# Final embedding stage split into a three-block pass and a one-block pass, with background expert work carried into the first, and its PSUM and SBUF buffers re-planned

A Trainium2 kernel in Tile, reviewed for correctness before it was run.

## The reference

~~~python
import jax, jax.numpy as jnp
from jax import lax
import numpy as np
D_MODEL = 2048
BATCH = 1
SEQ = 512
DEPTH = 1
HEAD_DIM = 128
N_Q_HEADS = 8
N_KV_HEADS = 2
Q_GROUP = N_Q_HEADS // N_KV_HEADS
ATTN_W = N_Q_HEADS * HEAD_DIM
KV_W = N_KV_HEADS * HEAD_DIM
Q_BLOCK = 128
ROPE_AXIS_DIM = HEAD_DIM // 2
ROPE_THETA = 10000.0
GRID_W = 64
CONV_W = D_MODEL // 2
CONV_K = 3
OFF_Q = 0
OFF_K = OFF_Q + ATTN_W
OFF_V = OFF_K + KV_W
OFF_CH = OFF_V + KV_W
OFF_CB = OFF_CH + CONV_W
OFF_CC = OFF_CB + CONV_W
OFF_GA = OFF_CC + CONV_W
OFF_GC = OFF_GA + D_MODEL
W_IN = OFF_GC + D_MODEL
PEER_HEADS = 8
PEER_N_KEYS = 128
PEER_N_EXPERTS = PEER_N_KEYS * PEER_N_KEYS
PEER_DK = 256
PEER_HALF = PEER_DK // 2
PEER_TOPK = 16
PEER_CHUNK = 128
PLE_DIM = 256
EPS = 1e-6
kernel_name = 'hybrid_gqa_shortconv_peer_encoder_block'
def rms_norm(x, g):
    xf = x.astype(jnp.float32)
    y = xf * lax.rsqrt(jnp.mean(xf * xf, axis=-1, keepdims=True) + EPS)
    return (y * g.astype(jnp.float32)).astype(x.dtype)
def axial_rope_tables(S):
    rows = S // GRID_W
    row = jnp.repeat(jnp.arange(rows, dtype=jnp.int32), GRID_W, total_repeat_length=S)
    col = jnp.tile(jnp.arange(GRID_W, dtype=jnp.int32), rows)
    inv = ROPE_THETA ** (-jnp.arange(0, ROPE_AXIS_DIM, 2, dtype=jnp.float32) / ROPE_AXIS_DIM)
    ang_r = row.astype(jnp.float32)[:, None] * inv[None, :]
    ang_c = col.astype(jnp.float32)[:, None] * inv[None, :]
    ang = jnp.concatenate([ang_r, ang_r, ang_c, ang_c], axis=-1)
    return jnp.cos(ang), jnp.sin(ang)
def apply_rope(x, cos, sin):
    xf = x.astype(jnp.float32)
    xs = xf.reshape(*x.shape[:-1], 2, 2, ROPE_AXIS_DIM // 2)
    rot = jnp.stack([-xs[..., 1, :], xs[..., 0, :]], axis=-2).reshape(x.shape)
    return (xf * cos[None, :, None, :] + rot * sin[None, :, None, :]).astype(x.dtype)
def block_attention(q, k, v):
    B, S = q.shape[0], q.shape[1]
    nblk = S // Q_BLOCK
    qb = q.reshape(B, nblk, Q_BLOCK, N_KV_HEADS, Q_GROUP, HEAD_DIM).transpose(1, 0, 3, 4, 2, 5)
    kt = k.transpose(0, 2, 1, 3)
    vt = v.transpose(0, 2, 1, 3)
    scale = HEAD_DIM ** -0.5
    def one_block(qblk):
        s = jnp.einsum('bkgqd,bksd->bkgqs', qblk, kt).astype(jnp.float32) * scale
        pr = jax.nn.softmax(s, axis=-1).astype(vt.dtype)
        return jnp.einsum('bkgqs,bksd->bkgqd', pr, vt)
    o = lax.map(one_block, qb)
    return o.transpose(1, 0, 4, 2, 3, 5).reshape(B, S, ATTN_W)
def short_conv(u, w):
    return lax.conv_general_dilated(
        u, w[:, None, :].astype(u.dtype), window_strides=(1,), padding=((1, 1),),
        dimension_numbers=('NWC', 'WIO', 'NWC'), feature_group_count=u.shape[-1])
def peer(h, w_q, sub_keys, u, v):
    B, S, D = h.shape
    T = B * S
    hc = h.reshape(T // PEER_CHUNK, PEER_CHUNK, D)
    def one_chunk(xc):
        q = (xc @ w_q).reshape(PEER_CHUNK, PEER_HEADS, 2, PEER_HALF)
        s = jnp.einsum('thpc,hpnc->thpn', q, sub_keys).astype(jnp.float32)
        sv, si = lax.top_k(s, PEER_TOPK)
        cand = (sv[:, :, 0, :, None] + sv[:, :, 1, None, :]).reshape(PEER_CHUNK, PEER_HEADS, PEER_TOPK * PEER_TOPK)
        cidx = (si[:, :, 0, :, None] * PEER_N_KEYS + si[:, :, 1, None, :]).reshape(PEER_CHUNK, PEER_HEADS, PEER_TOPK * PEER_TOPK)
        tv, tpos = lax.top_k(cand, PEER_TOPK)
        eidx = jnp.take_along_axis(cidx, tpos, axis=-1)
        gate = jax.nn.softmax(tv, axis=-1).astype(xc.dtype)
        a = jnp.einsum('td,thkd->thk', xc, u[eidx])
        hid = jax.nn.gelu(a, approximate=False) * gate
        return jnp.einsum('thk,thkd->td', hid, v[eidx])
    return lax.map(one_chunk, hc).reshape(B, S, D)
def setup_inputs(seed: int = 0) -> dict:
    key = jax.random.key(seed)
    ks = jax.random.split(key, 20)
    f32 = jnp.float32
    nrm = lambda k, shape, s: jax.random.normal(k, shape, f32) * s
    gain = lambda k, shape: 1.0 + 0.05 * jax.random.normal(k, shape, f32)
    return {
        'x': nrm(ks[0], (BATCH, SEQ, D_MODEL), 1.0),
        'p': nrm(ks[1], (DEPTH, BATCH, SEQ, PLE_DIM), 1.0),
        'g_mix': gain(ks[2], (DEPTH, D_MODEL)),
        'w_in': nrm(ks[3], (DEPTH, D_MODEL, W_IN), D_MODEL ** -0.5),
        'g_q': gain(ks[4], (DEPTH, HEAD_DIM)),
        'g_k': gain(ks[5], (DEPTH, HEAD_DIM)),
        'conv_w': nrm(ks[6], (DEPTH, CONV_K, CONV_W), CONV_K ** -0.5),
        'w_attn_out': nrm(ks[7], (DEPTH, ATTN_W, D_MODEL), ATTN_W ** -0.5),
        'w_conv_out': nrm(ks[8], (DEPTH, CONV_W, D_MODEL), CONV_W ** -0.5),
        'w_out': nrm(ks[9], (DEPTH, D_MODEL, D_MODEL), D_MODEL ** -0.5),
        'g_ffn': gain(ks[10], (DEPTH, D_MODEL)),
        'w_peer_q': nrm(ks[11], (DEPTH, D_MODEL, PEER_HEADS * PEER_DK), D_MODEL ** -0.5),
        'peer_sub_keys': nrm(ks[12], (DEPTH, PEER_HEADS, 2, PEER_N_KEYS, PEER_HALF), PEER_HALF ** -0.5),
        'peer_u': nrm(ks[13], (DEPTH, PEER_N_EXPERTS, D_MODEL), D_MODEL ** -0.5),
        'peer_v': nrm(ks[14], (DEPTH, PEER_N_EXPERTS, D_MODEL), PEER_HEADS ** -0.5),
        'g_ple': gain(ks[15], (DEPTH, D_MODEL)),
        'w_ple': nrm(ks[16], (DEPTH, PLE_DIM, D_MODEL), PLE_DIM ** -0.5),
        'w_ple_gate': nrm(ks[17], (DEPTH, D_MODEL, D_MODEL), D_MODEL ** -0.5),
    }
def reference(x, p, g_mix, w_in, g_q, g_k, conv_w, w_attn_out, w_conv_out, w_out,
              g_ffn, w_peer_q, peer_sub_keys, peer_u, peer_v, g_ple, w_ple, w_ple_gate):
    B, S, _ = x.shape
    cos, sin = axial_rope_tables(S)
    for i in range(DEPTH):
        h = rms_norm(x, g_mix[i])
        z = h @ w_in[i]
        q = z[..., OFF_Q:OFF_K].reshape(B, S, N_Q_HEADS, HEAD_DIM)
        k = z[..., OFF_K:OFF_V].reshape(B, S, N_KV_HEADS, HEAD_DIM)
        v = z[..., OFF_V:OFF_CH].reshape(B, S, N_KV_HEADS, HEAD_DIM)
        c_h = z[..., OFF_CH:OFF_CB]
        c_b = z[..., OFF_CB:OFF_CC]
        c_c = z[..., OFF_CC:OFF_GA]
        gate_a = z[..., OFF_GA:OFF_GC]
        gate_c = z[..., OFF_GC:W_IN]
        q = apply_rope(rms_norm(q, g_q[i]), cos, sin)
        k = apply_rope(rms_norm(k, g_k[i]), cos, sin)
        y_attn = block_attention(q, k, v) @ w_attn_out[i]
        y_conv = (c_b * short_conv(c_c * c_h, conv_w[i])) @ w_conv_out[i]
        merged = jax.nn.sigmoid(gate_a) * y_attn + jax.nn.sigmoid(gate_c) * y_conv
        x = x + merged @ w_out[i]
        x = x + peer(rms_norm(x, g_ffn[i]), w_peer_q[i], peer_sub_keys[i], peer_u[i], peer_v[i])
        x = x + (p[i] @ w_ple[i]) * jax.nn.sigmoid(rms_norm(x, g_ple[i]) @ w_ple_gate[i])
    return x
_drawn_inputs = setup_inputs
def setup_inputs(seed=0):
    import zlib
    import numpy as np
    out = dict(_drawn_inputs(seed))
    spreads = {}
    factors = {'g_q': 8.0, 'g_k': 7.56, 'g_ple': 6.606}
    for name, (base, spread) in spreads.items():
        noise = np.random.default_rng([zlib.crc32(name.encode()), seed]).standard_normal(out[name].shape)
        drawn = base * np.exp(spread * noise) if base else spread * noise
        out[name] = __import__('jax').numpy.asarray(drawn.astype(out[name].dtype))
    for name, factor in factors.items():
        out[name] = (out[name] * factor).astype(out[name].dtype)
    return out
~~~

## The kernel before

This version passed the check below.

Parts that the change does not touch are left out, as marked.

~~~python
from contextlib import ExitStack
import numpy as np
import concourse.bass as bass
import concourse.tile as tile
from concourse import mybir
from concourse._compat import with_exitstack
F32 = mybir.dt.float32
F32R = mybir.dt.float32r
BF16 = mybir.dt.bfloat16
I32 = mybir.dt.int32
U32 = mybir.dt.uint32
AF = mybir.ActivationFunctionType
ALU = mybir.AluOpType
AX = mybir.AxisListType
P = 128
D = 2048
S = 512
NB = S // P
KC = D // P
HD = 128
NQ, NKV = 8, 2
ATTN_W = 1024
KV_W = 256
CONV_W = 1024
OFF_CH = ATTN_W + 2 * KV_W
OFF_CB = OFF_CH + CONV_W
OFF_CC = OFF_CB + CONV_W
OFF_GA = OFF_CC + CONV_W
OFF_GC = OFF_GA + D
W_IN = OFF_GC + D
PH = 8
TOPK = 16
PLE = 256
EPS = 1e-6
GRID_W = 64
NE = 16384
KKY = 2
WSG = 1
BGQ = 2.2
WSR = 8
BGA = 1.0
BGE = 0
LA = 24
BGV = 1.5
WSP = 8
WS0 = 4
BGF = 1.6
EV0 = 2
BG0 = 1.2
BGU = 1.5
BG1 = 2.2
BG2 = 1.5
BGD = 1.7
STEP = 2.45
VB = 7
WSH = 8
LAGC = 8
AHEAD = 3
NACT = 1
NROWS = 4
@with_exitstack
def block_kernel(ctx: ExitStack, tc: tile.TileContext, a, out):
    nc = tc.nc
    ctx.enter_context(tc.manual_schedule())
    def pool(name, bufs=1, **kw):
        return tc.tile_pool(name=name, bufs=bufs, **kw)
    cp = ctx.enter_context(pool("const"))
    wp = ctx.enter_context(pool("wts", side="right"))
    dp = ctx.enter_context(pool("dram", space=bass.MemoryType.DRAM))
    pp = ctx.enter_context(pool("psum", space=bass.MemoryType.PSUM))
    LOW, HIGH = ("b0", "b1", "b2", "b3"), ("b4", "b5", "b6", "b7")
    highs = ExitStack()
    high = [highs.enter_context(pool("psum_high", space=bass.MemoryType.PSUM))]
    every = [LOW + HIGH]
    banks_used = {}
    def bank(name, group=None):
        group = group or every[0]
        i = banks_used[group] = banks_used.get(group, -1) + 1
        tag = group[i % len(group)]
        return (pp if tag in LOW else high[0]).tile([P, 512], F32, name=name, tag=tag, bufs=1)
    class Stream:
        def __init__(self):
            self.items, self.loaded, self.parts, self.halves = [], 0, [], []
            self.used, self.share, self.turn = 0, 0, 0
        def add(self, w, k0, kn, n0, nn, raw=False, tile_of=None):
            self.items.append((w, k0, kn, n0, nn, raw, tile_of))
        def load(self, n=4):
            while self.loaded < len(self.items):
                w, k0, kn, n0, nn, raw, tile_of = self.items[self.loaded]
                if self.loaded >= self.used + getattr(tile_of, "depth", n):
                    break
                t = tile_of() if tile_of else wp.tile([P, kn * nn], F32, name="wraw", tag="wraw", bufs=4)
                src = w(k0, kn, n0, nn)
                if len(src.shape) == 4:
                    nc.sync.dma_start(t.rearrange("p (g k n) -> p g k n", g=src.shape[1], n=nn), src)
                else:
                    nc.sync.dma_start(t.rearrange("p (k n) -> p k n", k=kn), src)
                t = t.rearrange("p (k n) -> p k n", k=kn)
                kp = kn if raw else 512 // nn
                first = len(self.parts)
                for k in range(0, kn, kp):
                    self.parts.append((t[:, k:k + kp, :], raw))
                self.halves.append((first, kp, kn))
                self.loaded += 1
        def split(self, upto):
            for i in range(getattr(self, "done", 0), min(upto + 1, len(self.parts))):
                t, raw = self.parts[i]
                if not raw:
                    sh = [P, t.shape[1], t.shape[2]]
                    h = wp.tile(sh, F32R, name="wh", tag="wh", bufs=4)
                    l = wp.tile(sh, F32R, name="wl", tag="wl", bufs=4)
                    nc.scalar.activation(h, t, AF.Copy)
                    self.turn = self.turn % 8 + self.share
                    (nc.gpsimd if self.turn >= 8 else nc.vector).tensor_sub(l, t, h.bitcast(F32))
                    self.parts[i] = ((h, l), raw)
                self.done = i + 1
        def next(self):
            self.load()
            first, kp, kn = self.halves[self.used]
            self.used += 1
            self.load()
            stream = self
            class Piece:
                def __getitem__(self, j):
                    i = first + j // kp
                    stream.split(i + AHEAD)
                    t, raw = stream.parts[i]
# ... lines 128 to 131 left out
    class Ring:
# ... lines 133 to 135 left out
        def __call__(self):
            i = self.i % (4 + 2 * NROWS)
            self.i += 1
            if i < 4:
                return wp.tile([P, 1024], F32, name="wraw", tag="wraw", bufs=4)
            if i % 2 == 0:
                self.t = rows("wring")
            return self.t[:, i % 2 * 1024:(i % 2 + 1) * 1024]
    def laid(name, kn0, nn0, off=0):
        w = a[name]
        def piece(k0, kn, n0, nn):
            j, n = k0 // kn0, kn // kn0
            assert nn == nn0 and (n0 - off) % nn == 0 and n * kn0 == kn and j * kn0 == k0
            i = (n0 - off) // nn
            if n == 1:
# ... lines 151 to 153 left out
    ring = Ring()
    ws = Stream()
    wi = laid("w_in_qkv", 2, 512)
    wic = laid("w_in_conv", 8, P, OFF_CH)
    wif = laid("w_in_gates", 4, 256, OFF_GA)
    w_ao, w_co = laid("w_attn_out", 4, 256), laid("w_conv_out", 4, 256)
    w_o, w_pq = laid("w_out", 2, 512), laid("w_peer_q", 4, 256)
    w_pg, w_pl = laid("w_ple_gate", 2, 512), laid("w_ple", 2, 512)
    def cols_f(w, kt, n0, raw=False, tile_of=None):
        for k0 in range(0, kt, 4):
            ws.add(w, k0, 4, n0, 256, raw, tile_of)
    def cols_t(w, kt, n0):
        for k0 in range(0, kt, 2):
            ws.add(w, k0, 2, n0, 512)
    for first in (True, False):
        for n in range(3 if first else 2):
            cols_t(wi, KC, n * 512)
        for c in range(8):
            for off in (OFF_CH, OFF_CC, OFF_CB):
                for k0 in (0, 8):
                    ws.add(wic, k0, 8, off + P * c, P, first, ring if first else None)
        for p_ in range(8):
            r = ring if first else None
            cols_f(wif, KC, OFF_GA + 256 * p_, False, r)
            cols_f(wif, KC, OFF_GC + 256 * p_, False, r)
            cols_f(w_ao, 8, 256 * p_, False, r)
            cols_f(w_co, 8, 256 * p_, False, r)
        for n in range(4):
            cols_t(w_o, KC, n * 512)
        for h in range(PH):
            cols_f(w_pq, KC, 256 * h, first)
    def mm3(ps, ah, al, bh, bl, first, last):
        nc.tensor.matmul(ps, ah, bh, start=first, stop=False)
        nc.tensor.matmul(ps, ah, bl, start=False, stop=False)
        nc.tensor.matmul(ps, al, bh, start=False, stop=last)
    ident = cp.tile([P, P], F32, name="ident")
    nc.gpsimd.memset(ident, 0.0)
    nc.gpsimd.affine_select(out=ident, in_=ident, compare_op=ALU.not_equal, fill=1.0, base=0,
                            pattern=[[-1, P]], channel_multiplier=1)
    def bcast(src, n):
        return bass.AP(tensor=src.tensor, offset=src.offset, ap=[[0, P], [1, n]])
    def rstd_of(ss, n, scale, dst, tmp_pool, nm):
        v = tmp_pool.tile([P, n], F32, name=nm + "v", tag="nt_v")
        r = tmp_pool.tile([P, n], F32, name=nm + "r", tag="nt_r")
        q = tmp_pool.tile([P, n], F32, name=nm + "q", tag="nt_q")
# ... lines 199 to 204 left out
        nc.vector.tensor_mul(dst, r, q)
    sm = ctx.enter_context(pool("small"))
    def transposed(src, hT, lT, b, nm):
        get = src if callable(src) else lambda q4: src[:, q4 * 512:(q4 + 1) * 512]
        ahead = [get(0), get(1)]
        late = []
        for q4 in range(4):
            s_ = ahead.pop(0)
            ps = bank(nm, LOW + HIGH[:2])
            for j in range(4):
                nc.tensor.transpose(ps[:, j * P:(j + 1) * P], s_[:, j * P:(j + 1) * P], ident)
            if q4 + 2 < 4:
                ahead.append(get(q4 + 2))
            pv = ps.rearrange("p (j t) -> p j t", t=P)
            hs = hT[:, q4 * 4:q4 * 4 + 4, b * P:(b + 1) * P]
            nc.scalar.activation(hs, pv, AF.Copy)
            late.append((lT[:, q4 * 4:q4 * 4 + 4, b * P:(b + 1) * P], pv, hs))
            if q4:
                l, p0_, h0_ = late.pop(0)
# ... lines 224 to 226 left out
    def turner(srcs, gain, tile_of, group=None, keep=None):
        scaled = {}
        def scale(q4):
            if q4 < 4:
                cs_ = slice(q4 * 512, (q4 + 1) * 512)
                for i, (x, r, dst, b) in enumerate(srcs):
                    t = scaled[q4, i] = tile_of()
                    nc.vector.scalar_tensor_tensor(t, x[:, cs_], r, gain[:, cs_], op0=ALU.mult, op1=ALU.mult)
                    if keep is not None and i == 0:
                        nc.scalar.activation(keep[:, cs_], t, AF.Copy)
        def turn(q4):
            if q4 < 4:
                pss = []
                for i in range(len(srcs)):
                    t = scaled.pop((q4, i))
                    ps = bank("tq", group)
                    for j in range(4):
                        nc.tensor.transpose(ps[:, j * P:(j + 1) * P], t[:, j * P:(j + 1) * P], ident)
                    pss.append(ps)
                scale(q4 + 2)
                for (x, r, dst, b), ps in zip(srcs, pss):
                    pv = ps.rearrange("p (j t) -> p j t", t=P)
                    d = [y[:, q4 * 4:q4 * 4 + 4, b * P:(b + 1) * P] for y in dst]
                    nc.scalar.activation(d[0], pv, AF.Copy)
                    if len(d) > 1:
                        nc.vector.tensor_sub(d[1], pv, d[0].bitcast(F32))
# ... lines 253 to 257 left out
    TB = 2 * P
    TR = S - P
    u_t, v_t = a["peer_u"][0], a["peer_v"][0]
    gd = dp.tile([16, P, P, 16], F32, name="gd")
    gad = dp.tile([LA - LAGC, P, TB], F32, name="gad")
    x1d = dp.tile([2, P, D], F32, name="x1d")
    x2d = dp.tile([P, D], F32, name="x2d")
    idxA, gateA, dots, rsA, gp, x2A = {}, {}, {}, {}, [], {}
    def block_tiles(p_, b):
        idxA[b] = p_.tile([P, P], I32, name=f"idx{b}")
        gateA[b] = p_.tile([P, P], F32, name=f"gateA{b}")
        dots[b] = p_.tile([P, P], F32, name=f"dots{b}")
    def rows(nm="rows"):
        return rp.tile([P, D], F32, name=nm, tag="rows", bufs=NROWS)
    tbufs = [4]
    def tmp(shape, dt=F32, nm="t1"):
        return lt.tile([P] + shape, dt, name=nm, tag="t1", bufs=tbufs[0])
    def tA_pair():
        return [lta.tile([P, KC, P], F32R, name="tA" + s, tag="tA" + s) for s in "HL"]
    ssq = sm.tile([P, 4, 4], F32, name="ssq3")
    def square(x, acc):
        junk = sm.tile([P, 512], BF16, name="junk")
        nc.scalar.activation(junk, x, AF.Square, accum_out=acc)
    class Bg:
        def __init__(self):
            self.gens, self.ahead, self.out, self.credit = [], [], 0, 0.0
        def add(self, g):
            self.gens.append(g)
        def fill(self):
            while self.gens:
                s = getattr(self, "held", None) or next(self.gens[0], None)
                self.held = None
                if s is None:
# ... lines 291 to 294 left out
                else:
                    s[2]()
                    self.ahead.append(s)
                    self.out += s[0]
        def settle(self):
            while self.ahead:
                self.step(False)
        def step(self, fill=True):
            if fill:
                self.fill()
            if not self.ahead:
                return False
            s = self.ahead.pop(0)
            s[3]()
            self.out -= s[0]
            self.credit -= s[1]
            return True
        def __call__(self, us):
            self.credit = min(self.credit + us, 30.0)
            while self.credit > 0 and self.step():
                pass
        def drain(self):
            while self.step():
                pass
# ... lines 319 to 375 left out
    def w_out(srcs, xts, us):
        nb = len(xts)
        ssn = sm.tile([P, nb, 4], F32, name="ssn", tag="ssn")
# ... lines 379 to 393 left out
        ssr = sm.tile([P, nb], F32, name="ssr", tag="ssr")
        rs1 = sm.tile([P, nb], F32, name="rs1", tag="rs1")
# ... lines 396 to 401 left out
    io16 = cp.tile([P, TOPK], BF16, name="io16")
    nc.gpsimd.iota(io16, pattern=[[1, TOPK]], base=0, channel_multiplier=0,
                   allow_small_or_imprecise_dtypes=True)
    io128 = cp.tile([P, P], F32, name="io128")
# ... lines 406 to 421 left out
    class Sel:
        def __init__(self, nb):
            self.nb = nb
            self.tv = lt.tile([P, nb, PH, TOPK], F32, name="tv", tag="tv")
            self.ij = [lt.tile([P, nb, P], F32, name=f"ij{s}", tag=f"ij{s}") for s in range(2)]
            self.gate = lt.tile([P, nb, P], F32, name="gate", tag="gate")
        def head(self, h, hp):
            nb, tv = self.nb, self.tv
            def t_(shape, dt, n, bufs=1):
                return lt.tile([P, nb] + shape, dt, name=n, tag=n, bufs=bufs)
# ... lines 432 to 441 left out
            z2 = lt.tile([P, nb, 100], F32, name="z2", tag="z")
# ... lines 443 to 474 left out
        def finish(self):
# ... lines 476 to 481 left out
            gs = lt.tile([P, nb * PH], F32, name="gs", tag="gs")
# ... lines 483 to 485 left out
    def scores(h, psA, psB, sel, blk):
        qA = tmp([256], nm="qa")
        nc.scalar.activation(qA, psA[:, :256], AF.Copy)
        hp = lt.tile([P, sel.nb, 2, P], F32, name="hp", tag="hp", bufs=2)
        if psB:
            qB = lt.tile([P, 2, TB], F32, name="qb", tag="h2B", bufs=6)
# ... lines 492 to 519 left out
        bg.add(u_steps(blk, h))
    def peer_q(tA, tB, sel, blk, us, before=None):
        run = []
        def advance():
# ... lines 524 to 562 left out
    hR = [actp.tile([P, KC, TR], F32R, name="hR" + s) for s in "HL"]
# ... lines 564 to 567 left out
    HW_ = P + 2
    x1_0 = fp.tile([P, D], F32, name="x1_0")
    h0 = [fp.tile([P, KC, P], F32R, name="h0" + s) for s in "HL"]
    conv0 = [fp.tile([P, 8, P], F32R, name="conv0" + s) for s in "HL"]
    attn0 = [fp.tile([P, 8, P], F32R, name="attn0" + s) for s in "HL"]
    kT = ap_.tile([P, NKV, S], F32, name="kT")
    vsb = ap_.tile([P, NB, KV_W], F32, name="vsb")
    cosT = ap_.tile([P, NB, HD], F32, name="cosT")
    sinT = ap_.tile([P, NB, HD], F32, name="sinT")
    gqk = ap_.tile([P, 2, HD], F32, name="gqk")
    cwT = ap_.tile([P, 24], F32, name="cwT")
    halo = ap_.tile([P, 8], F32, name="halo")
    def h_of(b):
        return (h0, 0) if b == 0 else (hR, (b - 1) * P)
    def tokens_by_512(blocks, us=0, also=None, group=None):
        pss = [bank("qkv", group) for _ in blocks]
        for kt in range(8):
# ... lines 585 to 594 left out
    with pool("p0", side="right") as p0:
        gmix = p0.tile([P, D], F32, name="gmix")
        xs = [x1_0] + [rows("x0") for _ in range(NB - 1)]
        for b in range(NB):
            if b:
                nc.sync.dma_start(xs[b], xv[b])
            else:
# ... lines 602 to 604 left out
                warm = sm.tile([P, 1], F32, name="warm", tag="rs0", bufs=4)
# ... lines 606 to 615 left out
        crow = p0.tile([24, P], F32, name="crow")
        nc.sync.dma_start(crow, a["conv_w"][0].rearrange("k (c p) -> (k c) p", p=P))
        def rms_x(b):
            sq = p0.tile([P, D], BF16, name="sq0")
            ss = sm.tile([P, 2], F32, name="ss0", bufs=2)
            rs = sm.tile([P, 1], F32, name="rs0", bufs=4)
# ... lines 622 to 660 left out
    h0f = h0fs.enter_context(pool("h0f", side="right")).tile([P, KC, HW_], F32, name="h0f")
# ... lines 662 to 665 left out
    def norm_rope(qp, x, nb, nh, b0, gi):
        n = nb * nh
        ss = sm.tile([P, n], F32, name="ssq", tag="ssq")
        rs = sm.tile([P, n], F32, name="rsq", tag="rsq")
        xf = x.rearrange("p b h d -> p (b h d)")
        x3 = x.rearrange("p b h d -> p (b h) d")
        r = qp.tile([P, nb, nh, HD], F32, name="rot", tag="t1")
# ... lines 673 to 698 left out
    def att_steps(qT, nq):
        with pool("soft", side="right") as sp:
            PT, prev, avq = {}, [], []
            def finish(h, b, pr):
# ... lines 703 to 705 left out
                if b == 0:
                    PT[h] = sp.tile([P, 4, nq * P], F32, name="PT", bufs=2)
# ... lines 708 to 718 left out
            for h in range(NQ):
                for b in range(nq):
# ... lines 721 to 724 left out
                    mx = sm.tile([P, 1], F32, name="mx", bufs=2)
                    sum_ = sm.tile([P, 1], F32, name="sum", bufs=2)
                    pr = sp.tile([P, S], F32, name="pr", bufs=3)
# ... lines 728 to 740 left out
            yield
    def conv_bank(tiles, x, nt, nm, us):
        ps = bank(nm, conv_banks[0])[:, :nt]
        for k0 in (0, 8):
# ... lines 745 to 754 left out
    def conv_steps(x, nt, out_, us):
        no = out_[0].shape[2]
        with pool("cv") as cv:
            for c in range(8):
                got = []
                yield from conv_bank(got, x, nt, "ch", us)
                u = cv.tile([P, nt], F32, name="chs", bufs=2)
# ... lines 762 to 764 left out
                o = cv.tile([P, no], F32, name="cvo", bufs=2)
# ... lines 766 to 779 left out
                nc.vector.tensor_sub(out_[1][:, c, :], o, out_[0][:, c, :].bitcast(F32))
    def side_by_side(main, other, every, us):
        live = True
        for i, _ in enumerate(main):
# ... lines 784 to 788 left out
    def att0():
        with pool("qk0", side="right") as qp:
            qk = qp.tile([P, 1, NQ, HD], F32, name="qk")
            kk = qp.tile([P, NB, NKV, HD], F32, name="kk")
# ... lines 793 to 810 left out
    qT0 = fp.tile([P, NQ, P], F32, name="qT0")
# ... lines 812 to 862 left out
    gp.append(gps.enter_context(pool("psum_rows", space=bass.MemoryType.PSUM)).tile([P, D], F32, name="gp"))
    tA = [lt.tile([P, KC, P], F32, name="tA", tag="tAH")]
    turn = turner([(x1_0, rs[:, 0:1], tA, 0)], gffn, lambda: lt.tile([P, 512], F32, name="h2T", bufs=3),
# ... lines 866 to 880 left out
    convR = [mp.tile([P, 8, TR], F32R, name="convR" + s) for s in "HL"]
    qts = ExitStack()
    qT = qts.enter_context(pool("qT", side="right")).tile([P, NQ, TR], F32, name="qT")
    def att_rest():
        with pool("qk", side="right") as qp:
            qk = qp.tile([P, NB - 1, NQ, HD], F32, name="qk")
# ... lines 887 to 904 left out
    attnR = [mb.tile([P, NQ, TR], F32R, name="attnR" + s) for s in "HL"]
# ... lines 906 to 910 left out
    mrg = mrs.enter_context(pool("mrg", side="right")).tile([P, KC, TR], F32, name="mrg")
    with pool("mix2") as m2:
        for p_ in range(8):
            sg = {}
            for nm, xh, xl, kt in (("ga", hH, hL, KC), ("gc", hH, hL, KC), ("ya", attnH, attnL, 8),
# ... lines 916 to 926 left out
                for n in range(2):
# ... lines 928 to 931 left out
                    elif nm == "gc":
                        sg["gc", n] = m2.tile([P, TR], F32, name="sgc", bufs=2)
# ... lines 934 to 936 left out
                    else:
                        g = sg["gc", n]
                        nc.vector.tensor_mul(g, ps, g)
                        nc.vector.tensor_add(sg[n], sg[n], g)
    mixb.close()
    mixs.close()
    acts.close()
    ac = ctx.enter_context(pool("accb"))
    accB = [ac.tile([P, D], F32, name=f"accB{b}") for b in range(2)]
    block_tiles(ac, 1)
    ring = ac.tile([P, 9, TB], F32, name="ring")
    mns = ExitStack()
    mn = mns.enter_context(pool("main"))
    picks = mn.tile([P, 4, TB], F32, name="picks")
    pickT = [picks[:, i, :] for i in range(4)]
    def tB_pair():
        return [mn.tile([P, KC, TB], F32R, name="tB" + s, tag="tB" + s) for s in "HL"]
    lts = ExitStack()
    lta = lts.enter_context(pool("tA"))
    x1_1 = lta.tile([P, D], F32, name="x1_1")
    mA, mB = tA_pair(), tB_pair()
    for c in range(0, KC, 2):
        for dst, t0 in ((mA, 0), (mB, P)):
            t = mrg[:, c:c + 2, t0:t0 + dst[0].shape[2]]
            h = dst[0][:, c:c + 2, :]
            nc.scalar.activation(h, t, AF.Copy)
            nc.vector.tensor_sub(dst[1][:, c:c + 2, :], t, h.bitcast(F32))
    mrs.close()
    tbufs[0] = 3
    lt = lts.enter_context(pool("late", side="right"))
    nc.sync.dma_start(x1_1, xv[1])
    for b in range(2):
        nc.sync.dma_start(accB[b], xv[2 + b])
    gffn = load_gffn(ring[:, :8, :].rearrange("p c t -> p (c t)"))
    keysT = load_keys(lt.tile([P, D], F32, name="keysT", tag="k8"))
    rs = w_out([(mA[0], mA[1], 0), (mB[0], mB[1], 0), (mB[0], mB[1], P)], [x1_1] + accB, BG1)
    nc.sync.dma_start(x1d[1], x1_1)
    tA, tB = tA_pair(), tB_pair()
    rsA[1] = rs[:, 0:1]
    turn = turner([(accB[0], rs[:, 1:2], tB, 0), (accB[1], rs[:, 2:3], tB, 1), (x1_1, rs[:, 0:1], tA, 0)], gffn,
                  lambda: lt.tile([P, 512], F32, name="h2B", tag="h2B", bufs=6))
    for q in range(1, 4):
        turn(q)
    sel = Sel(3)
    ws.share = WSH
    sel_rest = peer_q(tA, tB, sel, 1, BG2)
    dns = ExitStack()
    def prepare():
# ... lines 985 to 988 left out
        for b in range(2):
            ps = bank("pkt", ("b2",))
            for i, t in enumerate((sel.ij[0], sel.ij[1], sel.gate)):
                nc.tensor.transpose(ps[:, i * P:(i + 1) * P], t[:, 1 + b, :], ident)
            for i in range(3):
                nc.scalar.activation(pickT[i][:, b * P:(b + 1) * P], ps[:, i * P:(i + 1) * P], AF.Copy)
        nc.scalar.mul(pickT[3], pickT[0], -1.0)
        lts.close()
        dn = dns.enter_context(pool("dense"))
        yield 1.0
        def one_hots(t0):
            oj = dn.tile([P, 4, P], F32, name="oj", tag="vraw", bufs=4)
            oi = dn.tile([P, 4, P], F32, name="oi", tag="vh" if t0 % 8 else "vl", bufs=VB)
# ... lines 1002 to 1008 left out
            for i in range(NACT, 4):
                t = slice(t0 + i, t0 + i + 1)
                (nc.gpsimd if i == NACT else nc.vector).tensor_scalar(
                    oi[:, i, :], io128, pickT[0][:, t], pickT[2][:, t], op0=ALU.is_equal, op1=ALU.mult)
            return oj, oi
        nxt = [one_hots(4 * i) for i in range(3)]
        for tg in range(16):
            st = dn.tile([P, P, 16], F32, name="Gst", tag="G", bufs=2)
            for q in range(4):
                t0 = tg * 16 + q * 4
                oj, oi = nxt.pop(0)
                if t0 + 12 < TB:
                    nxt.append(one_hots(t0 + 12))
                ps = bank("Gp", ("b2", "b3"))
                for i in range(4):
                    nc.tensor.matmul(ps[:, i * P:(i + 1) * P], oj[:, i, :], oi[:, i, :], start=True, stop=True)
                nc.scalar.activation(st[:, :, q * 4:q * 4 + 4].rearrange("p i t -> p t i"),
                                     ps.rearrange("p (t i) -> p t i", t=4), AF.Copy)
                yield 1.3
            nc.scalar.dma_start(gd[tg], st)
    dn = None
    NCH = NE // P
    LAG = LAGC
    uq, ga, hidp, gt = {}, {}, {}, {}
    uraw, vraw, vspl = {}, {}, {}
    def load_u(c):
        for s in range(2):
            t = wp.tile([P, D // 2], F32, name="uraw", tag="wraw", bufs=4)
            nc.sync.dma_start(t, a["peer_u_cols"][c, :, s * 1024:(s + 1) * 1024])
            uraw[c, s] = t.rearrange("p (k e) -> p k e", e=P)
    def load_v(p_, q):
        t = dn.tile([P, 2, 512], F32, name="vraw", tag="vraw", bufs=4)
        nc.sync.dma_start(t, a["peer_v_tiles"][p_, q].rearrange("p (c d) -> p c d", c=2))
        vraw[p_, q] = t
    def split_v(p_, q, parts):
        t = vraw[p_, q]
        for i in parts:
            h = dn.tile([P, 512], F32R, name="vh", tag="vh", bufs=VB)
            l = dn.tile([P, 512], F32R, name="vl", tag="vl", bufs=VB)
            nc.scalar.activation(h, t[:, i, :], AF.Copy)
            (nc.vector if only[0] and i else nc.gpsimd).tensor_sub(l, t[:, i, :], h.bitcast(F32))
            vspl[p_, q, i] = (h, l)
    def load_G(g8):
        t = dn.tile([P, 16, 8, 16], F32, name="G", tag="G", bufs=2)
        nc.sync.dma_start(t.rearrange("p g i t -> p g (i t)"),
                          gd[:, :, g8 * 8:(g8 + 1) * 8, :].rearrange("g j i t -> j g (i t)"))
        gt[g8] = t
    def split_u(c, q):
        t = uraw[c, q // 2][:, q % 2 * 4:q % 2 * 4 + 4, :]
        h = wp.tile([P, 4, P], F32R, name="uh", tag="wh", bufs=4)
        l = wp.tile([P, 4, P], F32R, name="ul", tag="wl", bufs=4)
        nc.scalar.activation(h, t, AF.Copy)
        (nc.gpsimd if q == 3 or (c < LA and q == 1) else nc.vector).tensor_sub(l, t, h.bitcast(F32))
        uq[c, q] = (h, l)
    def A(c, q, ps):
        h, l = uq.pop((c, q))
        for j in range(4):
            k = q * 4 + j
            mm3(ps, h[:, j, :], l[:, j, :], tB[0][:, k, :], tB[1][:, k, :], k == 0, k == KC - 1)
    def hid_of(c):
        i = c % 2
        if i == 0:
            hidp[c // 2] = [dn.tile([P, 2, TB], F32R, name="hid" + s, tag="hid" + s, bufs=4) for s in "HL"]
        h, l = hidp[c // 2]
        g = gt[c // 8][:, :, c % 8, :]
        if c < SP:
            t = picks[:, c % 4, :]
        else:
            t = ga.pop(c)
        nc.vector.tensor_mul(t.rearrange("p (g t) -> p g t", t=16), t.rearrange("p (g t) -> p g t", t=16), g)
        nc.scalar.activation(h[:, i, :], t, AF.Copy)
        nc.vector.tensor_sub(l[:, i, :], t, h[:, i, :].bitcast(F32))
        if 0 < c < SP - 3:
            load_ga(c + 3)
    def load_ga(c):
        nc.sync.dma_start(picks[:, c % 4, :], gad[c])
    def V(r, q, tb):
        ps = bank("o", ("b2", "b3"))
        ts_ = slice(tb * P, (tb + 1) * P)
        for c in range(4):
            h, l = hidp[2 * r + c // 2]
            i = c % 2
            vh, vl = vspl[2 * r + c // 2, q, i]
            mm3(ps, h[:, i, ts_], l[:, i, ts_], vh, vl, c == 0, c == 3)
        if tb:
            for c in range(4):
                del vspl[2 * r + c // 2, q, c % 2]
        add_up()
        full.append((q, tb, ps, r == NCH // 4 - 1))
    full = []
    sums = []
    def add_up():
        while sums:
            square(*sums.pop(0))
        while full:
            q, tb, v, last = full.pop()
            o = accB[tb][:, q * 512:(q + 1) * 512]
            nc.vector.tensor_add(o, v, o)
            if last:
                sums.append((o, ssq[:, tb, q:q + 1]))
    vq = [(2 * r + s, q) for r in range(NCH // 4) for q in range(4) for s in range(2)]
    vi = [0, 0]
# ... lines 1111 to 1121 left out
    prep = prepare()
    only = [False]
    SP = LA - LAG
    def v_step(n):
        d = n // 2
        if n % 2 == 0:
            g = (d + 10) // 8
            if d % 8 == 6 and 1 < g < NCH // 8:
                load_G(g)
            for i in {0: (), 1: (d + 3,), 2: (d + 3,), 3: (d + 3, d + 4)}[d % 4]:
# ... lines 1132 to 1139 left out
    for q in range(4):
        split_u(0, q)
        next(prep, None)
    pa, dve = None, 0.0
    for c in range(NCH + LAG):
        if c + 1 < NCH:
            load_u(c + 1)
        if c < NCH:
            pa = bank("a", ("b0", "b1"))[:, :TB]
        if c == LA - 5:
            for _ in prep:
# ... lines 1151 to 1156 left out
            load_G(1)
        if LA - 4 < c < LA:
            v_load(1)
        if c == LA - 1:
            only[0] = True
            v_split()
            v_load(1)
            v_split()
        if c == LA:
            for i in range(4):
                hid_of(i)
            for n in range(2 * SP):
                v_step(n)
                bg(BGV)
        only[0] = c >= NCH or c == LA - 1
        if c == NCH + LAG - 2:
            gple = ring[:, :8, :].rearrange("p c t -> p (c t)")
            nc.sync.dma_start(gple, bcast(a["g_ple"], D))
        for q in range(4):
            if c < NCH:
                A(c, q, pa)
            if c + 1 < NCH:
                split_u(c + 1, q)
            if c < LA:
                dve += BGD
                while dve > 0:
                    dve -= next(prep, 100.0)
            if q % 2 == 1 and c >= LA:
                v_step(2 * (c - LAG) + q // 2)
            bg((BG0 if c < LA - 5 else BG0 / 3) if c < LA else BGU if c < NCH else BGV / 2)
        if c < NCH:
            t = ring[:, c % 9, :]
            nc.scalar.activation(t, pa, AF.Gelu)
            if c < SP:
                nc.scalar.dma_start(gad[c], t)
            else:
                ga[c] = t
    add_up()
    add_up()
    bg.drain()
    x2A[0] = rows("x2")
    nc.sync.dma_start(x2A[0], x2d)
    dns.close()
    mns.close()
    gps.close()
    high[0] = ctx.enter_context(pool("psum_last", space=bass.MemoryType.PSUM))
    ws = Stream()
    for n in range(4):
        cols_t(w_pg, KC, n * 512)
        cols_t(w_pl, 2, n * 512)
    ov = out[0].rearrange("(b p) d -> b p d", p=P)
    ws.share = WSP
    lp = ctx.enter_context(pool("ple"))
    x2 = [x2A[0], x2A[1]] + accB
    ws.load()
    pT = [lp.tile([P, 2, S], F32R, name=nm) for nm in ("pTH", "pTL")]
    praw = lp.tile([P, 2, S], F32, name="praw")
    nc.sync.dma_start(praw, a["p_cols"].rearrange("p (j t) -> p j t", t=S))
    nc.scalar.activation(pT[0], praw, AF.Copy)
    nc.gpsimd.tensor_sub(pT[1], praw, pT[0].bitcast(F32))
    def embed(blocks, ws, kn, ssq):
        nb = len(blocks)
        zH, zL = (lp.tile([P, KC, S], F32R, name=nm, tag=nm) for nm in ("zH", "zL"))
        ss = sm.tile([P, nb], F32, name="ss3", tag="ss3")
        rs = sm.tile([P, nb], F32, name="rs3", tag="rs3")
        nc.vector.reduce_sum(ss, ssq, axis=AX.X)
        rstd_of(ss, nb, 1.0 / D, rs, sm, "n3")
        turn = turner([(x2[b], rs[:, i:i + 1], (zH, zL), i) for i, b in enumerate(blocks)], gple,
                      lambda: lp.tile([P, 512], F32, name="h3", bufs=9), HIGH)
        for n in range(4):
            ns = slice(n * 512, (n + 1) * 512)
            gts = [bank("gt", LOW) for _ in blocks]
            for k0 in range(0, KC, kn):
                if n == 0 and k0 % 4 == 0:
                    turn(k0 // 4 + 1)
                w = ws.next()
                for j in range(kn):
                    k = k0 + j
                    for i in range(nb):
                        bs = slice(i * P, (i + 1) * P)
                        mm3(gts[i], zH[:, k, bs], zL[:, k, bs], *w[j], k == 0, k == KC - 1)
            pw = [bank("pw", HIGH) for _ in blocks]
            w = ws.next()
            for j in range(2):
                for i, b in enumerate(blocks):
                    bs = slice(b * P, (b + 1) * P)
                    mm3(pw[i], pT[0][:, j, bs], pT[1][:, j, bs], w[j][0], w[j][1], j == 0, j == 1)
            for i, b in enumerate(blocks):
                sg = lp.tile([P, 512], F32, name="sg3", bufs=3)
                nc.scalar.activation(sg, gts[i], AF.Sigmoid)
                nc.vector.tensor_mul(sg, pw[i], sg)
                nc.vector.tensor_add(x2[b][:, ns], x2[b][:, ns], sg)
                nc.sync.dma_start(ov[b][:, ns], x2[b][:, ns])
    embed([2, 3, 0, 1], ws, 2, ssq)
_INS = ["x", "p", "g_mix", "w_in", "g_q", "g_k", "conv_w", "w_attn_out", "w_conv_out", "w_out",
        "g_ffn", "w_peer_q", "peer_sub_keys", "peer_u", "peer_v", "g_ple", "w_ple", "w_ple_gate"]
_FLAT = {"g_mix", "g_q", "g_k", "g_ffn", "g_ple"}
_PIECES = {"w_attn_out": (4, 256), "w_conv_out": (4, 256), "w_out": (2, 512), "w_peer_q": (4, 256),
           "w_ple": (2, 512), "w_ple_gate": (2, 512)}
def rope_tables():
    half = HD // 2
    pos = np.arange(S)
    inv = (np.float32(10000.0) ** (-np.arange(0, half, 2, dtype=np.float32) / np.float32(half))).astype(np.float32)
    row = (pos // GRID_W).astype(np.float32)[:, None] * inv[None, :]
    col = (pos % GRID_W).astype(np.float32)[:, None] * inv[None, :]
    ang = np.concatenate([row, row, col, col], axis=-1).astype(np.float32)
    sign = np.where((np.arange(HD) // 32) % 2 == 0, -1.0, 1.0).astype(np.float32)
    return np.cos(ang).astype(np.float32), (np.sin(ang) * sign).astype(np.float32)
def columns_first(u):
    u = np.asarray(u).reshape(NE // P, P, KC, P)
    return np.ascontiguousarray(u.transpose(0, 3, 2, 1)).reshape(NE // P, P, D)
def pieces(w, kn, nn):
    w = np.asarray(w)
    k, n = w.shape
    w = w.reshape(k // (kn * P), kn, P, n // nn, nn)
    return np.ascontiguousarray(w.transpose(3, 0, 2, 1, 4)).reshape(n // nn, k // (kn * P), P, kn * nn)
def kernel(**inputs):
    import concourse.bacc as _bacc
    from concourse.bass_utils import run_bass_kernel_spmd as _run
    nc = _bacc.Bacc("TRN2", target_bir_lowering=False, num_devices=1)
    arrays, aps = {}, {}
    def give(name, v):
        v = np.ascontiguousarray(v)
        arrays[f"in_{name}_dram"] = v
        aps[name] = nc.dram_tensor(f"in_{name}_dram", v.shape, mybir.dt.from_np(v.dtype),
                                   kind="ExternalInput").ap()
        if name in _FLAT:
            aps[name] = aps[name][0]
    for name in _INS:
        if name in _PIECES:
            give(name, pieces(inputs[name][0], *_PIECES[name]))
        elif name == "w_in":
            give("w_in_qkv", pieces(inputs[name][0][:, :OFF_CH], 2, 512))
            give("w_in_conv", pieces(inputs[name][0][:, OFF_CH:OFF_GA], 8, P))
            give("w_in_gates", pieces(inputs[name][0][:, OFF_GA:], 4, 256))
        elif name == "p":
            give("p_cols", pieces(np.asarray(inputs[name])[0, 0].T, 2, S)[0, 0])
        elif name == "peer_sub_keys":
            keys = np.asarray(inputs[name])[0].reshape(2 * PH, P, P)
# ... lines 1296 to 1303 left out
    out = nc.dram_tensor("out_dram", (1, S, D), F32, kind="ExternalOutput").ap()
# ... lines 1305 to 1309 left out
~~~

## The change

The closing stage used to wait for the background gather work of block 1 to drain before it treated all four token blocks together. The change runs blocks 2, 3 and 0 first while the rest of block 1's background work is issued between their matmuls. Block 1 then gets a short pass of its own. The `w_ple` products are computed up front and kept in SBUF for the first pass, so that pass needs only the low four PSUM banks while the background accumulator `gp` still holds the high four.

~~~diff
--- before.py
+++ after.py
@@ -46,9 +46,11 @@
 WS0 = 4
 BGF = 1.6
 EV0 = 2
 BG0 = 1.2
-BGU = 1.5
+BGU = 1.25
+BGP = 2.1
+WSL = 0
 BG1 = 2.2
 BG2 = 1.5
 BGD = 1.7
 STEP = 2.45
@@ -1192,63 +1194,80 @@
             else:
                 ga[c] = t
     add_up()
     add_up()
-    bg.drain()
-    x2A[0] = rows("x2")
-    nc.sync.dma_start(x2A[0], x2d)
     dns.close()
     mns.close()
-    gps.close()
-    high[0] = ctx.enter_context(pool("psum_last", space=bass.MemoryType.PSUM))
     ws = Stream()
-    for n in range(4):
-        cols_t(w_pg, KC, n * 512)
-        cols_t(w_pl, 2, n * 512)
+    for first in (True, False):
+        for n in range(4):
+            cols_t(w_pl, 2, n * 512)
+        for n in range(4):
+            cols_t(w_pg, KC, n * 512)
     ov = out[0].rearrange("(b p) d -> b p d", p=P)
     ws.share = WSP
     lp = ctx.enter_context(pool("ple"))
-    x2 = [x2A[0], x2A[1]] + accB
     ws.load()
+    x2 = [lp.tile([P, D], F32, name="x2_0"), None] + accB
+    nc.sync.dma_start(x2[0], x2d)
     pT = [lp.tile([P, 2, S], F32R, name=nm) for nm in ("pTH", "pTL")]
-    praw = lp.tile([P, 2, S], F32, name="praw")
-    nc.sync.dma_start(praw, a["p_cols"].rearrange("p (j t) -> p j t", t=S))
-    nc.scalar.activation(pT[0], praw, AF.Copy)
-    nc.gpsimd.tensor_sub(pT[1], praw, pT[0].bitcast(F32))
-    def embed(blocks, ws, kn, ssq):
+    for j in range(2):
+        praw = lp.tile([P, 512], F32, name="praw", tag="h3", bufs=6)
+        nc.sync.dma_start(praw, a["p_cols"][:, j * S:(j + 1) * S])
+        nc.scalar.activation(pT[0][:, j], praw, AF.Copy)
+        nc.gpsimd.tensor_sub(pT[1][:, j], praw, pT[0][:, j].bitcast(F32))
+    def embed(blocks, ssq, turns, us):
         nb = len(blocks)
-        zH, zL = (lp.tile([P, KC, S], F32R, name=nm, tag=nm) for nm in ("zH", "zL"))
+        zH, zL = (lp.tile([P, KC, nb * P], F32R, name=nm, tag=nm) for nm in ("zH", "zL"))
         ss = sm.tile([P, nb], F32, name="ss3", tag="ss3")
         rs = sm.tile([P, nb], F32, name="rs3", tag="rs3")
         nc.vector.reduce_sum(ss, ssq, axis=AX.X)
         rstd_of(ss, nb, 1.0 / D, rs, sm, "n3")
+        pws = []
+        if nb > 1:
+            kept = lp.tile([P, nb, D], F32, name="kept")
+        for n in range(4):
+            w = ws.next()
+            ps = [bank("pw", LOW if nb > 1 else HIGH) for _ in blocks]
+            for j in range(2):
+                for i, b in enumerate(blocks):
+                    bs = slice(b * P, (b + 1) * P)
+                    mm3(ps[i], pT[0][:, j, bs], pT[1][:, j, bs], w[j][0], w[j][1], j == 0, j == 1)
+            if nb > 1:
+                pws.append([kept[:, i, n * 512:(n + 1) * 512] for i in range(nb)])
+                for i in range(nb):
+                    nc.scalar.activation(pws[n][i], ps[i], AF.Copy)
+            else:
+                pws.append(ps)
+            bg(2 * us)
         turn = turner([(x2[b], rs[:, i:i + 1], (zH, zL), i) for i, b in enumerate(blocks)], gple,
-                      lambda: lp.tile([P, 512], F32, name="h3", bufs=9), HIGH)
+                      lambda: lp.tile([P, 512], F32, name="h3", tag="h3", bufs=6), turns)
         for n in range(4):
             ns = slice(n * 512, (n + 1) * 512)
-            gts = [bank("gt", LOW) for _ in blocks]
-            for k0 in range(0, KC, kn):
+            gts = [bank("gt", LOW[:nb] if nb > 1 and n == 0 else LOW) for _ in blocks]
+            for k0 in range(0, KC, 2):
                 if n == 0 and k0 % 4 == 0:
                     turn(k0 // 4 + 1)
                 w = ws.next()
-                for j in range(kn):
+                for j in range(2):
                     k = k0 + j
                     for i in range(nb):
                         bs = slice(i * P, (i + 1) * P)
                         mm3(gts[i], zH[:, k, bs], zL[:, k, bs], *w[j], k == 0, k == KC - 1)
-            pw = [bank("pw", HIGH) for _ in blocks]
-            w = ws.next()
-            for j in range(2):
-                for i, b in enumerate(blocks):
-                    bs = slice(b * P, (b + 1) * P)
-                    mm3(pw[i], pT[0][:, j, bs], pT[1][:, j, bs], w[j][0], w[j][1], j == 0, j == 1)
+                bg(us)
             for i, b in enumerate(blocks):
-                sg = lp.tile([P, 512], F32, name="sg3", bufs=3)
+                sg = lp.tile([P, 512], F32, name="sg3", bufs=2)
                 nc.scalar.activation(sg, gts[i], AF.Sigmoid)
-                nc.vector.tensor_mul(sg, pw[i], sg)
+                nc.vector.tensor_mul(sg, pws[n][i], sg)
                 nc.vector.tensor_add(x2[b][:, ns], x2[b][:, ns], sg)
                 nc.sync.dma_start(ov[b][:, ns], x2[b][:, ns])
-    embed([2, 3, 0, 1], ws, 2, ssq)
+    embed([2, 3, 0], ssq[:, :3], LOW[3:], BGP)
+    bg.drain()
+    gps.close()
+    high[0] = ctx.enter_context(pool("psum_last", space=bass.MemoryType.PSUM))
+    x2[1] = x2A[1]
+    ws.share = WSL
+    embed([1], ssq[:, 3:], LOW, 0)
 _INS = ["x", "p", "g_mix", "w_in", "g_q", "g_k", "conv_w", "w_attn_out", "w_conv_out", "w_out",
         "g_ffn", "w_peer_q", "peer_sub_keys", "peer_u", "peer_v", "g_ple", "w_ple", "w_ple_gate"]
 _FLAT = {"g_mix", "g_q", "g_k", "g_ffn", "g_ple"}
 _PIECES = {"w_attn_out": (4, 256), "w_conv_out": (4, 256), "w_out": (2, 512), "w_peer_q": (4, 256),
~~~

## The check

The check is the build for the chip, then a run in the instruction-level simulator with its race detector on. The run must end, and the outputs must be finite and agree with the reference within bounds. The ways it can end:

A. it passes
B. a data race: two accesses to the same memory (SBUF, PSUM or DRAM) that nothing orders, a PSUM bank conflict among them
C. a semaphore race: a wait that different increments can meet, or an increment or clear that is not ordered with a wait and can change what the wait sees
D. deadlock or hang: instructions wait on each other for ever, whether the build finds the cycle, the simulator stops, or the run times out
E. NaN or inf turns up in an output or on the way
F. wrong values: finite, but they differ from the reference by more than the check allows
G. a read of memory that was never written or still holds another tile's data, or an access out of bounds
H. the build refuses the kernel: no space, an operand or instruction that the hardware rules do not allow, or a check of the builder such as low-precision accumulation
I. the chip stops the program with an error

## The review, before the run

**Least trusted place: the PSUM bank given to the transposes of the first pass.** `embed([2, 3, 0], ssq[:, :3], LOW[3:], BGP)` passes `turns = ("b3",)` into `turner`, which has not changed. For each `q4`, `turn` loops over three sources. Each trip calls `ps = bank("tq", group)`, transposes into it and does `pss.append(ps)`. Only after that loop, and after `scale(q4 + 2)`, do the ACT copy and the DVE `tensor_sub(d[1], pv, ...)` read the three tiles. `bank` creates every tile with `bufs=1`, so all three want the single slot `b3`.

With real numbers for `q4 = 0`:
- PE transposes source 0 into tile 1 of `b3`. The transpose of source 1 is the first write of tile 2. It must wait until tile 1 is released, which needs its copy and its `tensor_sub`.
- That `tensor_sub` stands behind `scale(2)` on DVE. Tag `h3` has 6 slots, all holding (0,0..2) and (1,0..2).
- `scale(2)` can write its first tile into the slot of (0,0). Its second tile needs the slot of (0,1), which is freed only by the transpose of source 1.
- So PE waits for the DVE subtraction, and DVE waits for PE two instructions earlier. That is a cycle.

Earlier uses do not meet this. The old call had four sources over the four `HIGH` banks. The one-source `turner` needs one bank. The middle three-source `turner` appears to use the default group, which has at least four banks.

The kernel enters `tc.manual_schedule()`. Its hand-counted lookahead (`nxt` with three plus one `vraw`, `V` with two banks and `add_up`) assumes program order on each engine. Only a scheduler that moved the subtraction ahead of `scale` would escape. If program order is kept globally, tile 2 is stuck even without the `h3` loop.

**Other banks, first pass.** The `pw` phase uses three of `LOW` per `n`, and each is copied to `kept` before the next request. At `n == 0`, `gts` takes b0..b2 through `LOW[:nb]`, disjoint from b3. For later `n`, three consecutive banks of four are distinct and were read before. The two `add_up()` calls consume the main loop's results first.

**Second pass.** `gps.close()` follows `bg.drain()`, and `psum_last` then supplies `HIGH`. Four `pw` tiles fill four distinct high banks. `turn(0)`, `gts`, `turn(1..3)` walk `LOW` as x, x+1, x+2, x+3, x, so `gts` at x+1 is not overwritten. The next `gts` gets x+1 after the sigmoid has read it. With one source per turn the cycle cannot form.

**SBUF space.** `lp` holds `x2_0` 8 KiB, `pT` 8, `h3` 12, `zH`/`zL` 48, `kept` 24 and `sg3` 4, about 104 KiB. The closed `main` and `dense` pools freed about 112 KiB (36 and 76), so it fits. The smaller second `zH`/`zL` reuse the same tags.

**x2d and ssq.** `x2[0]` is read from `x2d` before the drain, so block 0's background work must already be traced. Main-loop credit falls by only 104 × 4 × 0.25 = 104 out of roughly 795, and the generators are consumed in order. The first pass gives back about 84 through `BGP`. The leftover should therefore belong to block 1, though the hidden step code cannot confirm it. `ssq[:, :3]` matches the order 2, 3, 0, and `x2[1] = x2A[1]` is set after the drain.

**Weight stream.** Each pass adds four `w_pl` pieces and then 4 × 8 `w_pg` pieces. `embed` calls `next()` 4 + 32 times in that order. `WSL = 0` sends every residual subtraction to DVE.

**Shapes and numerics.** `p_cols` is [128, 1024], so each half is [128, 512]. The `praw` tiles share `h3` and are consumed before the wrap. The `mm3` products are unchanged, and keeping `pw` in fp32 loses nothing. Tile tracks the dependencies, so a race is unlikely.

Chances: A 16%, B 1%, C 1%, D 71%, E 2%, F 2%, G 3%, H 3%, I 1%.
Forecast: D

## The result

The version deadlocked.

~~~text
DeadlockException: Deadlock detected!
Tile tq_34200 (needed by I-34201, InstMatmult from kernel.py::246) is waiting for a slot of tag 'b3' of pool 'psum' (bufs=1); all of that tag's slots are held by tq_34195.
Tile h3_34212 (needed by I-34213, InstTensorScalarPtr from kernel.py::236) is waiting for a slot of tag 'h3' (without tag= or offset=, a tile's tag is its name) of pool 'ple' (bufs=6); all of that tag's slots are held by h3_34185, h3_34187, h3_34189, h3_34191, h3_34193, h3_34210.
Tile wraw_34285 (needed by I-34286, InstDMACopy from kernel.py::99) is waiting for a slot of tag 'wraw' (without tag= or offset=, a tile's tag is its name) of pool 'wts' (bufs=4); all of that tag's slots are held by wraw_34056, wraw_34100, wraw_34144, wraw_34252.
If the tiles on a line above must be live at the same time, raise bufs= for their tag or give some of them another tag.
  line 1324, in kernel: with tile.TileContext(nc) as tc:
~~~

## The repair

A later version passed the same check. Against the failing version:

~~~diff
--- before.py
+++ after.py
@@ -233,31 +233,37 @@
                 cs_ = slice(q4 * 512, (q4 + 1) * 512)
                 for i, (x, r, dst, b) in enumerate(srcs):
                     t = scaled[q4, i] = tile_of()
                     nc.vector.scalar_tensor_tensor(t, x[:, cs_], r, gain[:, cs_], op0=ALU.mult, op1=ALU.mult)
                     if keep is not None and i == 0:
                         nc.scalar.activation(keep[:, cs_], t, AF.Copy)
         def turn(q4):
             if q4 < 4:
                 pss = []
-                for i in range(len(srcs)):
-                    t = scaled.pop((q4, i))
-                    ps = bank("tq", group)
-                    for j in range(4):
-                        nc.tensor.transpose(ps[:, j * P:(j + 1) * P], t[:, j * P:(j + 1) * P], ident)
-                    pss.append(ps)
-                scale(q4 + 2)
-                for (x, r, dst, b), ps in zip(srcs, pss):
+                def evict():
+                    (x, r, dst, b), ps = pss.pop(0)
                     pv = ps.rearrange("p (j t) -> p j t", t=P)
                     d = [y[:, q4 * 4:q4 * 4 + 4, b * P:(b + 1) * P] for y in dst]
                     nc.scalar.activation(d[0], pv, AF.Copy)
                     if len(d) > 1:
                         nc.vector.tensor_sub(d[1], pv, d[0].bitcast(F32))
+                banks = group(q4) if callable(group) else group
+                for i, src in enumerate(srcs):
+                    if banks and len(pss) == len(banks):
+                        evict()
+                    t = scaled.pop((q4, i))
+                    ps = bank("tq", banks)
+                    for j in range(4):
+                        nc.tensor.transpose(ps[:, j * P:(j + 1) * P], t[:, j * P:(j + 1) * P], ident)
+                    pss.append((src, ps))
+                scale(q4 + 2)
+                while pss:
+                    evict()
         scale(0)
         scale(1)
         turn(0)
         return turn
     xv = a["x"][0].rearrange("(b p) d -> b p d", p=P)
     TB = 2 * P
     TR = S - P
     u_t, v_t = a["peer_u"][0], a["peer_v"][0]
     gd = dp.tile([16, P, P, 16], F32, name="gd")
@@ -1254,19 +1260,19 @@
                         bs = slice(i * P, (i + 1) * P)
                         mm3(gts[i], zH[:, k, bs], zL[:, k, bs], *w[j], k == 0, k == KC - 1)
                 bg(us)
             for i, b in enumerate(blocks):
                 sg = lp.tile([P, 512], F32, name="sg3", bufs=2)
                 nc.scalar.activation(sg, gts[i], AF.Sigmoid)
                 nc.vector.tensor_mul(sg, pws[n][i], sg)
                 nc.vector.tensor_add(x2[b][:, ns], x2[b][:, ns], sg)
                 nc.sync.dma_start(ov[b][:, ns], x2[b][:, ns])
-    embed([2, 3, 0], ssq[:, :3], LOW[3:], BGP)
+    embed([2, 3, 0], ssq[:, :3], lambda q4: LOW[3:] if q4 else LOW, BGP)
     bg.drain()
     gps.close()
     high[0] = ctx.enter_context(pool("psum_last", space=bass.MemoryType.PSUM))
     x2[1] = x2A[1]
     ws.share = WSL
     embed([1], ssq[:, 3:], LOW, 0)
 _INS = ["x", "p", "g_mix", "w_in", "g_q", "g_k", "conv_w", "w_attn_out", "w_conv_out", "w_out",
         "g_ffn", "w_peer_q", "peer_sub_keys", "peer_u", "peer_v", "g_ple", "w_ple", "w_ple_gate"]
 _FLAT = {"g_mix", "g_q", "g_k", "g_ffn", "g_ple"}
~~~

## Which parts matter

Each of these was run through the same check:

- only the part of the repair at lines 242 to 249 (from `for i in range(len(srcs)):`) of the failing version: was refused by the build ("  line 1318, in kernel: with tile.TileContext(nc) as tc:")
- the repair without its part at lines 255 to 255 (from `scale(0)`) of the failing version: was refused by the build ("  line 1318, in kernel: with tile.TileContext(nc) as tc:")
- the repair without its part at lines 1263 to 1263 (from `embed([2, 3, 0], ssq[:, :3], LOW[3:], BGP)`) of the failing version: passed the check

## Why

**The fault.** Two lines of the change meet in the unchanged `turner`. `embed([2, 3, 0], ssq[:, :3], LOW[3:], BGP)` gives three sources one bank, `b3`. `tag="h3", bufs=6` leaves exactly two rounds of three scaled tiles, where the earlier call had 9 slots.

Code order in the failing `turn` is:
- the transposes of all sources;
- `scale(q4 + 2)`;
- the ACT copy and DVE `tensor_sub` that read each PSUM tile.

The numbers fit `turn(0)` of the first pass. The `h3` holders 34185 to 34193 step by two, as the back-to-back writes of `scale(0)` and `scale(1)` do. The first of those six, by the same step 34183, is no longer a holder. `tq_34195` with four transposes ends at 34199, so `tq_34200` is source 1. A third `tq` and its transposes end at 34209, so `h3_34210` and `h3_34212` are the first and second tiles of `scale(2)`.

1. In code order the holder `tq_34195` comes before the waiter `tq_34200`, and the `tensor_sub` that releases the holder comes after both, behind `scale(2)`. PE therefore waits at source 1 for DVE.
2. The holders `h3_34185` to `h3_34193` come before the waiter `h3_34212`. The next release is of `h3_34185`, the scaled tile of source 1, which needs source 1's transposes. These precede `h3_34212` in code and are stuck in step 1. DVE therefore waits for PE.

Source 0's scaled tile was freed, and `h3_34210` took its slot. DVE had thus passed the point where PE stood, so the engines are not held to one global order. The cycle comes from DVE's own order.

The `wraw_34285` line looks like a consequence. It is a weight load that follows `turn(0)` in code. It waits for raw pieces whose splitting copies on ACT also come later than `turn(0)`'s copies.

**The repair.** The rewritten `turn` is the cure. `if banks and len(pss) == len(banks):` calls `evict()` before a bank is requested again. With one bank, source 0's copy and subtraction now precede source 1's transposes and `scale(q4 + 2)`. They need nothing later than source 0, so these two waits point backwards in code. `while pss: evict()` handles what remains. The order of work changes, so this removes the cycle rather than hiding it. Calls with no group keep their old order, because `banks` is then `None`.

The runs decide on the `embed` line: without `lambda q4: LOW[3:] if q4 else LOW` the repair still passed. That line is not needed for the check. It lets `turn(0)` draw on the four low banks before `gts` claims any, so its three sources need no early eviction, which should reduce serialisation (not measured).

The two halves of the `turn` rewrite cannot be separated. With the part at 242 to 249 but without that at 255, `evict` is defined but nothing transposes. Both such runs were refused by the build. The printed line names only the `TileContext`, so the exact reason is not shown.

**Not settled.** Returning `h3` to 9 slots would let `scale(2)` finish without source 1's transposes and might also break the cycle (not run). By the code, `turn(2)` and `turn(3)` could not close this loop, since `scale(4)` and `scale(5)` do nothing, while `turn(1)` could (not run).

## On a chip

The build stopped on the slot cycle, so no program reached a chip. If the same per-engine order were emitted with its waits, PE and DVE would each wait for the other and the kernel would hang. This rests on the code and on the Trainium skill's "Debugging Trainium Hangs", which gives an unsatisfiable set of dependencies as a usual cause; it was not run.

## The review in hindsight

The review was right in both cause and letter. The deciding step was to read the unchanged `turn` against the new argument: three requests for the single slot of `b3`, with the reader "behind `scale(2)` on DVE". It then counted six `h3` slots and found that the second tile of `scale(2)` needed source 1's transposes. The first two `Tile` lines of the tool message show exactly these two waits.

One statement was conditional, and its condition did not hold here: "If program order is kept globally, tile 2 is stuck even without the `h3` loop." The holder `h3_34210` shows that DVE ran past PE's blocked transposes, so order is not global. The shortage of `h3` slots is thus a real half of the cycle. The review counted the six slots but did not say that the change had cut them from 9.

Its scan of the second pass held: the one-source call on `LOW` was left alone and the later version passed.

## What to carry to other kernels

When a call hands fewer banks or slots to an unchanged helper, count the tiles the helper requests before the first instruction that frees one. If the count exceeds the slots, look at what stands ahead of the freeing instruction on its own engine, and whether that work needs the blocked engine. Two buffers shrunk in one change can close a cycle between them, so count them together. Evicting before a bank is requested again removed this cycle with the one bank kept.
